# A change to a kernel

A Trainium2 kernel in raw Bass. Each change is traced through the code before it is run; then its result is given, and at the end why.

## The inputs

From the reference program:

~~~python
D_MODEL = 1024
BATCH = 1
SEQ = 1024
DEPTH = 2
DEC_BATCH = 8
DEC_SEQ = 8
PAST_LEN = 8192
PAGE_SIZE = 128
HEAD_DIM = 64
A_WIDTH = D_MODEL // 4
B_WIDTH = D_MODEL // 2
C_WIDTH = D_MODEL - A_WIDTH - B_WIDTH
A_HEADS = A_WIDTH // HEAD_DIM
B_HEADS = B_WIDTH // HEAD_DIM
B_KV_HEADS = B_HEADS // 2
C_HEADS = C_WIDTH // HEAD_DIM
MIX_WIDTH = A_WIDTH + B_WIDTH + C_WIDTH
IDX_HEADS = 8
IDX_DIM = 64
TOPK_MAX = 256
Q_BLOCK = 128
ROT_DIM = HEAD_DIM // 4
ROPE_THETA = 500000.0
MLSTM_CHUNK = 64
DECAY_LORA = 64
AAA_LORA = 64
GATE_LORA = 128
RWKV_LN_EPS = 64e-5
NORM_EPS = 1e-6
D_FF = ((8 * D_MODEL + 767) // 768) * 256
A_SPLITS = (A_WIDTH, A_WIDTH, A_WIDTH, A_WIDTH, 2 * A_HEADS)
B_SPLITS = (B_WIDTH, B_KV_HEADS * HEAD_DIM, B_KV_HEADS * HEAD_DIM,
            IDX_HEADS * IDX_DIM, IDX_DIM, IDX_HEADS)
C_SPLITS = (C_WIDTH, C_WIDTH, C_WIDTH, DECAY_LORA, AAA_LORA, GATE_LORA)
A_PROJ = sum(A_SPLITS)
B_PROJ = sum(B_SPLITS)
C_PROJ = sum(C_SPLITS)
~~~

The reference program's inputs, by name, type and shape:

~~~text
x_prompt: float32 [1, 1024, 1024]
x_sample: float32 [8, 8, 1024]
cache_k: float32 [2, 640, 128, 4, 64]
cache_v: float32 [2, 640, 128, 4, 64]
cache_idx_k: float32 [2, 640, 128, 64]
state_mlstm_C: float32 [2, 8, 4, 64, 64]
state_mlstm_n: float32 [2, 8, 4, 64]
state_mlstm_m: float32 [2, 8, 4]
state_rwkv_shift: float32 [2, 8, 1024]
state_rwkv_S: float32 [2, 8, 4, 64, 64]
page_table: int32 [8, 64]
norm_mix: float32 [2, 1024]
w_in: float32 [2, 1024, 3664]
mlstm_gate_b: float32 [2, 8]
mlstm_norm: float32 [2, 256]
rwkv_mu: float32 [2, 1024]
rwkv_w0: float32 [2, 256]
rwkv_w2: float32 [2, 64, 256]
rwkv_a0: float32 [2, 256]
rwkv_a2: float32 [2, 64, 256]
rwkv_g2: float32 [2, 128, 256]
rwkv_k_k: float32 [2, 256]
rwkv_k_a: float32 [2, 256]
rwkv_r_k: float32 [2, 4, 64]
rwkv_ln_w: float32 [2, 256]
rwkv_ln_b: float32 [2, 256]
w_out: float32 [2, 1024, 1024]
norm_ffn: float32 [2, 1024]
w_gate: float32 [2, 1024, 2816]
w_up: float32 [2, 1024, 2816]
w_down: float32 [2, 2816, 1024]
norm_final: float32 [1024]
~~~

## The kernel

This version passes the check below. Parts that the changes do not touch are left out, as marked.

~~~python
from contextlib import ExitStack
import math
import numpy as np
import concourse.bass as bass
from concourse import mybir
F32 = mybir.dt.float32
U32 = mybir.dt.uint32
I32 = mybir.dt.int32
BF16 = mybir.dt.bfloat16
ALU = mybir.AluOpType
ACT = mybir.ActivationFunctionType
AX = mybir.AxisListType.X
P = 128
D = 1024
KT = D // P
SEQ = 1024
# ... lines 17 to 19 left out
NS = DB * DT
NT = SEQ // P
TILES = NT + 1
ROWS = TILES * P
# ... lines 24 to 37 left out
DFF = 2816
FT = DFF // P
# ... lines 40 to 95 left out
def nth_load(t, par):
    return 8 * t + (8 if par else 16)
def walk_tiles(eng, step, tail=None):
    step(0, 0, behind=False)
# ... lines 100 to 106 left out
def stage_front(nc, l, io, sc, const):
    PR = 5
    SMALL = BIW0 + IH - BIK0 + 2 * AH
    IK, IQ, Q, KV = range(4)
    COLS = [None, BIQ0, B0, BK0, C0, C0 + 512, 0, 512]
    FIRST_C, FIRST_A = 4, 6
    ORDER = [NT] + list(range(NT))
    UNITS = [(IK, NT), (IQ, NT)] + [(c, t) for c in (IK, IQ) for t in range(NT)] + [(c, t) for c in range(Q, len(COLS)) for t in ORDER]
# ... lines 115 to 133 left out
    with Stage(nc) as st:
        nT = st.sb("nT", [P, KT, ROWS])
# ... lines 136 to 142 left out
        pr = [st.sb(f"proj{b}", [P, 512]) for b in range(PR)]
# ... lines 144 to 167 left out
        one = st.sb("one", [P, 1])
# ... lines 169 to 172 left out
        pp = [st.ps(f"pp{i}", [P, 512]) for i in range(2)]
# ... lines 174 to 180 left out
        (g_loaded, ws_loaded, angles, sumsq, root, normed, xT_psum, nT_ready, chunk_done, chunk_out, rotated, turned, turned_out, chain_s, fixed) = (st.sem(n) for n in (
            "g_loaded", "w_small_loaded", "angles_loaded", "sumsq", "root", "normed", "xT_psum", "nT_ready", "chunk_done", "chunk_out", "rotated", "turned", "turned_out", "dve_chain", "fixed"))
        w_loaded = [st.sem(f"w_loaded{b}") for b in range(2)]
        x_loaded = [st.sem(f"x_loaded{o}") for o in range(TILES)]
        stored = [st.sem(f"stored{b}") for b in range(PR)]
        t_stored = [st.sem(f"turned_stored{b}") for b in range(2)]
        (pages_l, idx_r, zeroed, i_loaded, iq_r, kt_p, kt_r, i_p, i_r, w_p, placed) = (st.sem(n) for n in (
# ... lines 188 to 191 left out
        with nc.Block() as block:
            @block.sync
            def _(sp):
# ... lines 195 to 198 left out
                def load_x(o):
                    sp.dma_start(x[o], sc["x"][ORDER[o] * P:(ORDER[o] + 1) * P, :]).then_inc(x_loaded[o], 16)
                def store_plain(u):
                    c, t = UNITS[u]
                    r, v, done = slice(t * P, (t + 1) * P), pr[u % PR], stored[u % PR]
                    if STORES[c]:
                        sp.wait_ge(chunk_out, u + 1)
# ... lines 206 to 216 left out
                def store_rotated(u):
                    c, t = UNITS[u]
                    r, v, done = slice(t * P, (t + 1) * P), pr[u % PR], stored[u % PR]
                    if c in (IK, KV):
                        sp.wait_ge(rotated, u + 1)
                    if c == IK:
# ... lines 223 to 225 left out
                def store_turned(u):
                    c, t = UNITS[u]
# ... lines 228 to 230 left out
                def all_stored(u):
                    for b in range(PR):
                        sp.wait_ge(stored[b], 16 * stores_on(b, u))
                def load_index():
                    sp.wait_ge(t_stored[0], 16)
                    sp.wait_ge(t_stored[1], 16)
                    sp.wait_ge(stored[0], 16 * STORES[IK])
# ... lines 238 to 246 left out
                def copy_kv():
                    all_stored(last_unit[KV])
                    for name, k in (("k", "k"), ("v", "v"), ("idx_k", "ik")):
                        flat = "o b t h d -> (o b t) (h d)" if name != "idx_k" else "o b t d -> (o b t) d"
                        sp.dma_start(io["p_" + name][bass.ds(l, 1)].rearrange(flat), sc[k][0:S, :]).then_inc(fixed, 16)
                        sp.dma_start(io["s_" + name][bass.ds(l, 1)].rearrange(flat), sc[k][S:S + NS, :]).then_inc(fixed, 16)
                def copy_shift():
# ... lines 254 to 256 left out
                    sp.dma_start(io["p_rwkv_shift"][bass.ds(l, 1)].rearrange("o b n -> (o b) n"), sc["pc"][S - 1:S, :]).then_inc(fixed, 16)
                    sp.dma_start(io["s_rwkv_shift"][bass.ds(l, 1)].rearrange("o b n -> (o b) n"),
# ... lines 259 to 296 left out
                sp.wait_ge(fixed, 160)
                for b in range(2):
                    sp.wait_ge(t_stored[b], 16 * NTURN // 2)
            @block.gpsimd
# ... lines 301 to 306 stand in the diff
                    if J >= RING:
                        pool.wait_ge(kt_p, J - RING + 1)
                    for f in range(2):
                        pool.indirect_dma_start(ring[J % RING][:, f, :, :].rearrange("p o d -> p (o d)"), None, table,
                                                bass.IndirectOffsetOnAxis(ap=idx[:, m, 2 * b + f:2 * b + f + 1], axis=0)).then_inc(got[J % RING], 16)
            @block.tensor
            def _(pe):
                def turn_in(o):
# ... lines 315 to 317 left out
                    for k in range(KT):
                        ins = pe.transpose(pt[k // 4][:, k % 4, :], xn[o % 2][:, k * P:(k + 1) * P], ident[:, :])
                        if k % 4 == 3:
                            ins.then_inc(xT_psum, 1)
                def slice_of(u, k0, k1):
# ... lines 323 to 329 stand in the diff
                    c, t = UNITS[u]
                    if c == IK:
                        pe.wait_ge(ws_loaded, 32)
                        pe.wait_ge(nT_ready, 2 * ORDER.index(t) + 2)
                    else:
                        pe.wait_ge(w_loaded[(c - 1) % 2], 16 * ((c - 1) // 2 + 1))
                    if u >= 2:
                        pe.wait_ge(chunk_out, u - 1)
                    n = len(pieces(u)) or 1
                    for i in range(n):
                        slice_of(u, KT * i // n, KT * (i + 1) // n)
                        if pieces(u):
                            piece(pieces(u)[i])
                def turn_out(u):
                    c, _ = UNITS[u]
                    pe.wait_ge(rotated, u + 1)
                    pe.wait_ge(turned_out, u)
                    v = qo[u % 2] if c in (IK, Q) else pr[u % PR]
# ... lines 348 to 385 left out
                def step(u):
                    if 2 <= u < TILES:
                        turn_in(u)
                    if u == START:
                        pe.wait_ge(nT_ready, 2 * TILES)
                        turn(0)
                        turn(1)
                        pe.wait_ge(iq_r, 1)
                    unit(u)
                    if u == ENDED:
                        weigh(NJ - 1)
                    k = u - COUNT0 - 1
                    if 0 <= k <= BITS:
                        pe.wait_ge(counted, k + 1)
                        pe.matmul(ptot[:, k:k + 1], pair, cnt[:, k:k + 1], start=True, stop=True).then_inc(total, 1)
                    elif k == BITS + 2:
                        pe.wait_ge(fin_c, 1)
                        pe.matmul(pfin[:, 0:2], pair, fin[:, :], start=True, stop=True)
                        pe.matmul(pfin[:, 2:3], below, fin[:, 1:2], start=True, stop=True).then_inc(fin_p, 1)
                    if 2 <= u < NTURN + 2:
                        turn_out(u - 2)
                turn_in(0)
                turn_in(1)
                for u in range(NU):
                    step(u)
# ... lines 411 to 414 left out
            def _(act):
                def square(o):
                    act.wait_ge(x_loaded[o], 16)
# ... lines 418 to 420 left out
                    act.wait_ge(sumsq, o + 1)
                    act.activation(stat[:, o, 1:2], stat[:, o, 0:1], ACT.Sqrt, bias=const["eps"][:, 0:1], scale=1.0 / D).then_inc(root, 1)
                def turn_in(o):
                    t = ORDER[o]
# ... lines 425 to 437 stand in the diff
                        act.wait_ge(w_p, J - 1)
                    if J < TURNED:
                        ins = act.activation(rl[J % 2][:, :], pi[J % 2][:, :], ACT.Relu, scale=HD ** -0.5)
                    else:
                        ins = act.activation(rl[J % 2][0:HD, 0:NS], pi[J % 2][0:HD, 0:NS], ACT.Relu, scale=HD ** -0.5)
                    ins.then_inc(i_r, 1)
                def copy_kt(J):
# ... lines 445 to 447 left out
                    act.activation(kt[J % 2][HD:P, :, :], pt[1][0:HD, :, :], ACT.Copy).then_inc(kt_r, 1)
# ... lines 449 to 452 left out
                def step(u):
                    if 1 <= u < TILES - 1:
                        square(u + 1)
                    if 2 <= u < TILES:
                        turn_in(u)
                    if u == START:
                        copy_kt(0)
                        copy_kt(1)
                    for J in pieces(u)[:-1]:
                        piece(J)
                    evict(u)
                    for J in pieces(u)[-1:]:
                        piece(J)
# ... lines 466 to 469 left out
                for u in range(NU):
                    step(u)
            @block.vector
            def _(dve):
# ... lines 474 to 478 left out
                def turn_in(o):
                    t = ORDER[o]
                    dve.wait_ge(xT_psum, 2 * o + 1)
                    dve.tensor_copy(nT[:, 0:4, t * P:(t + 1) * P], pt[0][:, :, :]).then_inc(nT_ready, 1)
                def rotate(u):
                    c, t = UNITS[u]
                    nh = (1, IH, BH, KVH)[c]
                    dve.wait_ge(rotated, u)
                    dve.wait_ge(chunk_out, u + 1)
                    v = pr[u % PR][:, 0:nh * HD].rearrange("p (h d) -> p h d", d=HD)
# ... lines 489 to 498 left out
                    if c in (IK, Q):
                        chain(ins)
                        dve.wait_ge(turned, max(u - 1, 0))
                        if c == IK:
                            for e in range(2):
                                ins = dve.tensor_copy(qo[u % 2][:, e * HD:(e + 1) * HD], pr[u % PR][:, 0:HD])
                        else:
                            q = pr[u % PR][:, :].rearrange("p (a e g d) -> p a g e d", a=2, e=2, g=2)
# ... lines 507 to 510 left out
                def turn_out(u):
                    n = TURNS[UNITS[u][0]]
# ... lines 513 to 516 left out
                def place_indices():
# ... lines 518 to 520 left out
                    dve.tensor_copy(pf[:, :], pages[:, :])
                    chain(dve.tensor_scalar(lq[:, :], const["lrow"][:, :], 1.0 / RUN, None, ALU.mult))
                    chain(dve.tensor_scalar(pf[:, :], pf[:, :], float(PAGE // RUN), lq[:, 0:1], ALU.mult, ALU.add))
                    for m in range(PIECES):
# ... lines 525 to 531 stand in the diff
                        r = slice(HD * f, HD * f + HD)
                        for e in range(2):
                            dve.tensor_copy(iq[r, :, f, :, :].rearrange("p b (j e) t -> p e j b t", e=2)[:, e], qa[r, e, :, :].rearrange("p j (b t) -> p j b t", t=DT))
                        dst = pk[r, :].rearrange("p (b x) -> p b x", x=P + DT)[:, :, f * NS:f * NS + DT]
# ... lines 536 to 574 left out
                def write_tables():
# ... lines 576 to 585 left out
                    n = slice(HALF, N)
# ... lines 587 to 602 left out
                def step(u):
                    if 1 <= u < TILES - 1:
                        norm(u + 1)
                    if 2 <= u < TILES:
                        turn_in(u)
                    if 1 <= u <= NTURN:
                        rotate(u - 1)
                    if u == START - 1:
                        lay_queries()
                    if u == START:
                        copy_kt(0)
                        copy_kt(1)
                    for J in pieces(u):
                        piece(J)
                    if u == ENDED:
                        place(PIECES)
                    if 2 <= u < NTURN + 2:
                        turn_out(u - 2)
                    k = u - COUNT0
                    if 0 <= k <= BITS:
                        select(k)
                    elif k == BITS + 1:
                        write_tables()
# ... lines 626 to 637 left out
def stage_mlstm(nc, l, io, sc, const):
    H1 = HD + 1
    CHAINED = 21
    def group(seqs, W, tiles, row0, tag):
        G, L = seqs, W // seqs
        with Stage(nc) as st:
# ... lines 644 to 736 left out
            def body(i):
# ... lines 738 to 753 left out
                with nc.Block() as block:
                    @block.sync
                    def _(sp):
                        def load(t):
                            sp.dma_start(a_s[t % 2][:, :], rows_at(sc["pa"], (i + t) * P + row0)).then_inc(a_loaded[t % 2], 16)
                        for t in range(1, min(T, 2)):
                            load(t)
                        for t in range(T):
# ... lines 762 to 764 left out
                            sp.dma_start(sc["y"][bass.ds((i + t) * P + row0, W), 0:AW], yo[t % 2][0:W, :]).then_inc(stored[t % 2], 16)
# ... lines 766 to 827 left out
                    def _(act):
                        def tile(t, b_):
# ... lines 830 to 832 left out
                            act.activation(qk[:, :, :], pq[:, :, 0:W], ACT.Copy).then_inc(qk_r, 1)
# ... lines 834 to 948 left out
            stored = st.sem("stored")
# ... lines 950 to 978 left out
def stage_rwkv(nc, l, io, sc, const):
    CHAINED = 30
    def group(seqs, W, tiles, row0, tag):
        G = seqs
        C = CHUNK if G == 1 else DT
        NC = W // C
# ... lines 985 to 987 left out
        with Stage(nc) as st:
# ... lines 989 to 1040 left out
            zeroed = st.sem("zeroed")
            turned = st.sem("turned")
            copied = st.sem("copied")
            with nc.Block() as block:
                @block.sync
                def _(sp):
# ... lines 1047 to 1056 left out
                    sp.wait_ge(zeroed, 1)
# ... lines 1058 to 1061 left out
                def _(dve):
                    dve.memset(wa2[:, :], 0.0).then_inc(zeroed, 1)
# ... lines 1064 to 1082 left out
            def body(i):
# ... lines 1084 to 1090 left out
                x_loaded, stored = ([st.sem(f"{n}{b}") for b in range(2)] for n in ("x_loaded", "stored"))
# ... lines 1092 to 1100 left out
                with nc.Block() as block:
                    @block.sync
                    def _(sp):
                        def load(t, b):
                            sp.dma_start(xs[b][:, :], rows_at(sc["pc"], (i + t) * P + row0)).then_inc(x_loaded[b], 16)
                            sp.dma_start(pvs[b][:, :], rows_at(sc["prev"], (i + t) * P + row0)).then_inc(x_loaded[b], 16)
                        for t in range(1, min(T, 2)):
                            load(t, t)
                        for t in range(T):
                            sp.wait_ge(y_r, t + 2)
                            sp.dma_start(sc["y"][bass.ds((i + t) * P + row0, W), AW + BW:D], yo[t % 2][0:W, :, :].rearrange("p h d -> p (h d)")).then_inc(stored[t % 2], 16)
# ... lines 1112 to 1115 left out
                    def _(act):
                        def tile(t, b):
# ... lines 1118 to 1124 left out
                            act.activation(lT[:, :, :], bk[0][:, 0:2 * W].rearrange("p (a t) -> p a t", a=2), ACT.Copy).then_inc(lora_T, 1)
                            act.wait_ge(lora_o, at(lora_o, 2))
                            act.activation(gg[0:W, :], bk[2][0:W, 0:CW], ACT.Copy).then_inc(g_out, 1)
# ... lines 1128 to 1137 left out
                            for n, b_ in enumerate((5, 6, 7, 0)):
                                act.wait_ge(tT_p, at(tT_p, n + 1))
                                act.activation(tT[:, n, :, :], hw(bk[b_], HD), ACT.Copy).then_inc(tT_r, 1)
# ... lines 1141 to 1240 left out
                    def _(dve):
                        def tile(t, b):
# ... lines 1243 to 1246 left out
                            if t:
                                dve.wait_ge(x_loaded[b], 32 * ((t + 1) // 2))
# ... lines 1249 to 1363 left out
            stored = st.sem("stored")
# ... lines 1365 to 1387 left out
    at = [0] * len(costs)
# ... lines 1389 to 1401 left out
def rwkv_strand(nc, st, l, io, sc, const, bk):
# ... lines 1403 to 1445 left out
    (loaded, zeroed, shifted, lora_in, lora_p, lora_T, lora_o, g_out, z_r, sig_r, ld_r, cum_p, ce_r, exp_r, dc_p, dc_r, ss_r, nrm_r, til_r, tT_p, tT_r, prod, prod_r) = (st.sem(n) for n in (
# ... lines 1447 to 1451 left out
    x_loaded, stored = ([st.sem(f"rw_{n}{b}") for b in range(2)] for n in ("x_loaded", "stored"))
# ... lines 1453 to 1467 left out
    def sync(sp):
        def load(t):
            b = t % 2
            sp.dma_start(xs[b][:, :], sc["pc"][t * P:(t + 1) * P, :]).then_inc(x_loaded[b], 16)
            sp.dma_start(pvs[b][:, :], sc["prev"][t * P:(t + 1) * P, :]).then_inc(x_loaded[b], 16)
        one = lambda n: layer(io[n], l)[0, :] if len(io[n].shape) == 2 else layer(io[n], l).rearrange("a b -> (a b)")
# ... lines 1474 to 1479 left out
        sp.wait_ge(zeroed, 1)
# ... lines 1481 to 1491 left out
        sp.wait_ge(y_r, NT)
        sp.dma_start(sc["y"][(NT - 1) * P:NT * P, AW + BW:D], yo[(NT - 1) % 2][:, :, :].rearrange("p h d -> p (h d)")).then_inc(stored[(NT - 1) % 2], 16)
# ... lines 1494 to 1496 left out
        for b in range(2):
            sp.wait_ge(stored[b], 8 * NT)
        yield
    def scalar(act):
        for t in range(NT):
# ... lines 1502 to 1509 left out
            act.activation(lT[:, :, :], bk[0][:, 0:2 * W].rearrange("p (a t) -> p a t", a=2), ACT.Copy).then_inc(lora_T, 1)
# ... lines 1511 to 1514 left out
            act.activation(gg[:, :], bk[2][:, 0:CW], ACT.Copy).then_inc(g_out, 1)
# ... lines 1516 to 1526 left out
            for n, b_ in enumerate((1, 2, 3, 0)):
                act.wait_ge(tT_p, at(tT_p, n + 1))
                act.activation(tT[:, n, :, :], hw(bk[b_], HD), ACT.Copy).then_inc(tT_r, 1)
# ... lines 1530 to 1533 left out
            for j in range(1, levels):
                act.wait_ge(Y_p, at(Y_p, j))
                act.activation(Y[:, :, :], hw(bk[2]), ACT.Copy).then_inc(Y_r, 1)
# ... lines 1537 to 1539 left out
            act.activation(U[:, :, :], hv(bk[1]), ACT.Copy).then_inc(U_r, 1)
            act.wait_ge(W_p, at(W_p, 1))
            act.activation(GT[:, :, :], hw(bk[3], HD), ACT.Copy).then_inc(W_r, 1)
            yield
            act.wait_ge(W_p, at(W_p, 2))
            act.activation(Wv[:, :, :], hv(bk[2]), ACT.Copy).then_inc(W_r, 1)
# ... lines 1546 to 1549 left out
            act.activation(y[:, :, :], hv(bk[0]), ACT.Copy).then_inc(y0_r, 1)
# ... lines 1551 to 1557 left out
    def tensor(pe):
# ... lines 1559 to 1647 left out
        pe.wait_ge(S_r, NC * NT)
        pe.wait_ge(y_r, NT)
# ... lines 1650 to 1653 left out
    def vector(dve):
# ... lines 1655 to 1657 left out
        dve.memset(wa2[:, :], 0.0).then_inc(zeroed, 1)
        dve.memset(ST[:, :, :], 0.0).then_inc(zeroed, 1)
        dve.wait_ge(zeroed, 2)
        dve.wait_ge(loaded, 16 * N_LOADED)
        for t in range(NT):
            at, b, x = counts(t), t % 2, xs[t % 2]
            chain = Chain(dve, chain_s, CHAINED * t)
            dve.wait_ge(x_loaded[b], 32 * (t // 2 + 1))
# ... lines 1666 to 1773 left out
def dsa_strand(nc, st, l, io, sc, const, bk):
# ... lines 1775 to 1801 left out
    pr = [area[:, 0, (2 + b) * SEQ:(3 + b) * SEQ] for b in range(2)]
    pT = [area[:, 1, b * SEQ:(b + 1) * SEQ] for b in range(2)]
    early = st.sb("early_bias", [P, 2 * P])
    one = st.sb("one", [P, 1])
# ... lines 1806 to 1825 left out
    stored = [st.sem(f"ds_stored{b}") for b in range(2)]
# ... lines 1827 to 1832 left out
    def sync(sp):
# ... lines 1834 to 1837 left out
        for n in range(1, len(costs)):
            if n == 8:
                sp.dma_start(kT[:, :, :], sc["kT"][:, :, 0:SEQ].rearrange("a p n -> p a n")).then_inc(k_loaded, 16)
            if n == len(IDX) + 24:
                sp.wait_ge(idx_p, chunk0[-1])
                sp.dma_start(qT[:, :, :], sc["qT"][:, :, 0:SEQ].rearrange("a p n -> p a n")).then_inc(k_loaded, 16)
                sp.dma_start(v[:, :, :], sc["v"][0:SEQ, :].rearrange("(t p) n -> p t n", p=P)).then_inc(k_loaded, 16)
# ... lines 1845 to 1849 left out
        for b in range(2):
            sp.wait_ge(stored[b], 8 * NT)
    def tensor(pe):
        def index(n):
            i, h = IDX[n]
            e = slice(HD * (h % 2), HD * (h % 2) + HD)
            for m, (c0, cw) in enumerate(seen(i)):
# ... lines 1857 to 1859 left out
                pe.matmul(bk[g % 4][:, 0:cw], iqT[e, h // 2, i * P:(i + 1) * P], ikT[e, c0:c0 + cw], start=True, stop=True).then_inc(idx_p, 1)
        def score(H):
# ... lines 1862 to 1864 left out
            for m, (c0, cw) in enumerate(seen(i)):
# ... lines 1866 to 1868 left out
                pe.matmul(bk[n % 2][:, 0:cw], qT[e, kv // 2 * 2 + g, i * P:(i + 1) * P], kT[e, kv // 2, c0:c0 + cw], start=True, stop=True).then_inc(s_p, 1)
# ... lines 1870 to 1912 left out
    def scalar(act):
        def relu(n):
# ... lines 1915 to 1917 left out
            for m, (c0, cw) in enumerate(seen(i)):
                g = chunk0[n] + m
                act.wait_ge(idx_p, g + 1)
                act.activation(rl[n % 2][:, c0:c0 + cw], bk[g % 4][:, 0:cw], ACT.Relu, scale=HD ** -0.5).then_inc(idx_r, 1)
# ... lines 1922 to 1924 left out
        def expo(H):
# ... lines 1926 to 1929 left out
            act.activation(pr[H % 2][:, 0:width(i)], s[H % 2][:, 0:width(i)], ACT.Exp, bias=mx[i % 2][:, 2, h:h + 1], scale=HD ** -0.5, accum_out=mx[i % 2][:, 3, h:h + 1]).then_inc(p_r, 1)
        def turned(H, m):
            i, h = HEADS[H]
            n = part0[H] + m
            c0, cw = seen(i)[m]
# ... lines 1935 to 1937 left out
            act.activation(pT[H % 2][:, c0:c0 + cw], pt[:, 0:cw], ACT.Copy).then_inc(pt_r, 1)
# ... lines 1939 to 1961 left out
    def vector(dve):
# ... lines 1963 to 2019 left out
        def mask_and_max(H):
# ... lines 2021 to 2025 left out
            for m, (c0, cw) in enumerate(seen(i)):
                n = part0[H] + m
                dve.wait_ge(s_p, n + 1)
                dve.tensor_tensor_reduce(s[H % 2][:, c0:c0 + cw], bk[n % 2][:, 0:cw], bias[:, c0:c0 + cw], 1.0, STRUCK, ALU.add, ALU.max, m_[:, m, h:h + 1]).then_inc(s_r, 1)
# ... lines 2030 to 2121 left out
def attend_strand(nc, st, l, io, sc, const, bk):
# ... lines 2123 to 2141 left out
    seen = st.sb("seen", [P, PAGE])
# ... lines 2143 to 2157 left out
    S = [st.sb(f"S{b}", [P, NKEY]) for b in range(2)]
# ... lines 2159 to 2169 left out
    (loaded, t_loaded, zeroed, turned_c, parted, pick_r, found_p, found_u, k_ready, bias_p, biased, q_r, kt_p, kt_r, qk, mx_r, e_r, pT_p, pd_r, v_used, o_p, y_r, chain_s) = (st.sem(n) for n in (
# ... lines 2171 to 2174 left out
    stored = [st.sem(f"at_stored{b}") for b in range(2)]
# ... lines 2176 to 2180 left out
    def sync(sp):
# ... lines 2182 to 2186 left out
        sp.dma_start(kn[:, :, :], sc["kT"][:, :, SEQ:SEQ + NS].rearrange("a p n -> p a n")).then_inc(loaded, 16)
        sp.dma_start(qs[:, :, :], sc["qT"][:, :, SEQ:SEQ + NS].rearrange("a p n -> p a n")).then_inc(loaded, 16)
        sp.dma_start(vn[:, :], sc["v"][SEQ:SEQ + NS, :]).then_inc(loaded, 16)
# ... lines 2190 to 2202 left out
    def gpsimd(pool):
        def rows_of(n, table, tiles, got, freed):
            if n >= RING:
                pool.wait_ge(freed, n - RING + 1)
            for f in range(2):
                pool.indirect_dma_start(tiles[n % RING][:, f, :], None, table,
                                        bass.IndirectOffsetOnAxis(ap=k_idx[:, n, f:f + 1], axis=0)).then_inc(got[n % RING], 16)
# ... lines 2210 to 2290 left out
    def scalar(act):
        def turn_in(n):
# ... lines 2293 to 2295 left out
            act.activation(kt[n % 2][:, :, :], pt[n % 2], ACT.Copy).then_inc(kt_r, 1)
# ... lines 2297 to 2308 left out
    def vector(dve):
# ... lines 2310 to 2382 left out
        dve.memset(pd[:, :, :], 0.0).then_inc(zeroed, 1)
        dve.wait_ge(zeroed, 1)
# ... lines 2385 to 2410 left out
def mlstm_strand(nc, st, l, io, sc, const, bk):
# ... lines 2412 to 2436 left out
    S = st.sb("m_scores", [P, AH, W])
# ... lines 2438 to 2464 left out
    a_loaded, stored = ([st.sem(f"ml_{n}{b_}") for b_ in range(2)] for n in ("a_loaded", "stored"))
    def sync(sp):
        def load(t):
            sp.dma_start(a_s[t % 2][:, :], sc["pa"][t * P:(t + 1) * P, :]).then_inc(a_loaded[t % 2], 16)
# ... lines 2469 to 2480 left out
        sp.wait_ge(y_r, NT)
        sp.dma_start(sc["y"][(NT - 1) * P:NT * P, 0:AW], yo[(NT - 1) % 2][:, :]).then_inc(stored[(NT - 1) % 2], 16)
# ... lines 2483 to 2488 left out
        for n in range(2):
            sp.wait_ge(stored[n], 8 * NT)
        yield
    def tensor(pe):
# ... lines 2493 to 2556 left out
        pe.wait_ge(c_r, NT)
        pe.wait_ge(nd_r, NT)
# ... lines 2559 to 2564 left out
    def scalar(act):
        for t in range(NT):
# ... lines 2567 to 2569 left out
            act.activation(qk[:, AH:2 * AH, :], pk, ACT.Copy).then_inc(k_r, 1)
# ... lines 2571 to 2580 left out
            act.activation(qk[:, 0:AH, :], pq, ACT.Copy).then_inc(q_r, 1)
# ... lines 2582 to 2695 left out
    return tile * NT + [2.0], sync, scalar, tensor, vector
# ... lines 2697 to 2718 left out
def stage_mix_out(nc, l, io, sc, const, nT):
    with Stage(nc) as st:
        w = st.sb("w_out", [P, KT, D])
# ... lines 2722 to 2726 left out
        yT = [st.sb(f"yT{b}", [P, KT, P]) for b in range(2)]
        stat = st.sb("stat", [P, TILES, 3])
        pm = [[st.ps(f"pm{b}{i}", [P, 512]) for i in range(2)] for b in range(2)]
        pt = [st.ps(f"pt{i}", [P, 4, P]) for i in range(4)]
        w_loaded, g_loaded, yT_psum, yT_ready, mixed, x_new, sumsq, root, chain_s, normed, nT_psum, nT_ready, stored = (st.sem(n) for n in (
            "w_loaded", "g_loaded", "yT_psum", "yT_ready", "mixed", "x_new", "sumsq", "root", "dve_chain", "normed", "nT_psum", "nT_ready", "stored"))
        y_loaded, x_loaded = ([st.sem(f"{n}{t}") for t in range(TILES)] for n in ("y_loaded", "x_loaded"))
        with nc.Block() as block:
            @block.sync
            def _(sp):
                def load(t):
                    sp.dma_start(y[:, t, :], sc["y"][t * P:(t + 1) * P, :]).then_inc(y_loaded[t], 16)
                    sp.dma_start(x[:, t, :], sc["x"][t * P:(t + 1) * P, :]).then_inc(x_loaded[t], 16)
                load(0)
                for k in range(0, KT, 4):
                    sp.dma_start(w[:, k:k + 4, :], layer(io["w_out"], l)[k * P:(k + 4) * P, :].rearrange("(k p) n -> p k n", p=P)).then_inc(w_loaded, 16)
                load(1)
                sp.dma_start(g[:, :], all_rows(layer(io["norm_ffn"], l)[0, :])).then_inc(g_loaded, 16)
                for t in range(2, TILES):
                    load(t)
                for t in range(TILES):
                    sp.wait_ge(x_new, 2 * t + 2)
# ... lines 2749 to 2751 left out
            def _(pe):
                ident = const["ident"][:, :]
                def turn_in(t):
                    pe.wait_ge(y_loaded[t], 16)
                    pe.wait_ge(yT_ready, 2 * t)
                    for k in range(KT):
# ... lines 2758 to 2760 left out
                def turn_out(t):
                    pe.wait_ge(normed, t + 1)
                    pe.wait_ge(nT_ready, 2 * t)
                    for k in range(KT):
# ... lines 2765 to 2768 left out
                pe.wait_ge(w_loaded, 32)
                for t in range(TILES):
                    if t + 1 < TILES:
                        turn_in(t + 1)
# ... lines 2773 to 2782 stand in the diff
            @block.scalar
            def _(act):
                def turn_in(t):
                    act.wait_ge(yT_psum, 2 * t + 2)
                    if t >= 2:
                        act.wait_ge(mixed, 2 * t - 2)
                    act.activation(yT[t % 2][:, 4:8, :], pt[1][:, :, :], ACT.Copy).then_inc(yT_ready, 1)
                def norm(t):
                    act.wait_ge(x_new, 2 * t + 2)
# ... lines 2792 to 2794 left out
                def turn_out(t):
                    act.wait_ge(nT_psum, 2 * t + 2)
                    act.activation(nT[:, 4:8, t * P:(t + 1) * P], pt[3][:, :, :], ACT.Copy).then_inc(nT_ready, 1)
# ... lines 2798 to 2807 left out
            def _(dve):
                chain = Chain(dve, chain_s)
                def turn_in(t):
                    dve.wait_ge(yT_psum, 2 * t + 1)
                    if t >= 2:
                        dve.wait_ge(mixed, 2 * t - 2)
                    dve.tensor_copy(yT[t % 2][:, 0:4, :], pt[0][:, :, :]).then_inc(yT_ready, 1)
# ... lines 2815 to 2819 left out
                    dve.scalar_tensor_tensor(out=xn[t % 2][:, :], in0=x[:, t, :], scalar=stat[:, t, 2:3], in1=g[:, :],
                                             op0=ALU.mult, op1=ALU.mult).then_inc(normed, 1)
                def add(t):
                    dve.wait_ge(x_loaded[t], 16)
# ... lines 2824 to 2830 stand in the diff
                turn_in(0)
                dve.wait_ge(g_loaded, 16)
                for t in range(TILES):
                    if t + 1 < TILES:
# ... lines 2835 to 2842 left out
LIVE = SEQ + NS
FF_COLS = ((0, 364), (364, 364), (728, LIVE - 728))
def ffn_up(nc, l, io, sc, const, nT, w_down, wd_loaded):
    NC = len(FF_COLS)
    with Stage(nc) as st:
        wb = [st.sb(f"wgu{b}", [P, 2, KT, P]) for b in range(2)]
# ... lines 2849 to 2851 left out
        h = [st.sb(f"hT{b}", [P, ROWS]) for b in range(2)]
# ... lines 2853 to 2857 left out
        stored = [st.sem(f"stored{b}") for b in range(2)]
        with nc.Block() as block:
            @block.sync
            def _(sp):
                def load(b, f):
                    for k, which in enumerate(("w_gate", "w_up")):
# ... lines 2864 to 2870 stand in the diff
                    sp.dma_start(w_down[:, k:k + 2, :], layer(io["w_down"], l)[k * P:(k + 2) * P, :].rearrange("(k p) n -> p k n", p=P)).then_inc(wd_loaded, 16)
                with sp.Fori(0, FT - 3, 2) as f:
                    for b in range(2):
                        store(b, f)
                        sp.wait_ge(stored[b], 8 * f + 16)
                        load(b, f + 2 + b)
                for b in range(2):
                    store(b, FT - 2)
                for b in range(2):
                    sp.wait_ge(stored[b], 8 * FT)
            @block.tensor
            def _(pe):
                with pe.Fori(0, FT - 1, 2) as f:
                    for b in range(2):
                        pe.wait_ge(w_loaded[b], 16 * f + 32)
                        for n, (c0, cw) in enumerate(FF_COLS):
                            pe.wait_ge(used, NC * f + NC * b + n + 1)
                            for which, bank, done in ((0, pg[n], gate_done), (1, pu[n], up_done)):
                                for k in range(KT):
                                    ins = pe.matmul(bank[:, 0:cw], wb[b][:, which, k, :], nT[:, k, c0:c0 + cw], start=(k == 0), stop=(k == KT - 1))
                                ins.then_inc(done, 1)
            @block.scalar
            def _(act):
                with act.Fori(0, FT - 1, 2) as f:
                    for m in range(2 * NC):
                        c0, cw = FF_COLS[m % NC]
                        act.wait_ge(gate_done, NC * f + m + 1)
                        act.wait_ge(used, NC * f + m + 2)
                        act.activation(e[m % 2][:, 0:cw], pg[m % NC][:, 0:cw], ACT.Exp, scale=-1.0).then_inc(exped, 1)
# ... lines 2900 to 2907 stand in the diff
                    for m in range(2 * NC):
                        c0, cw = FF_COLS[m % NC]
                        dve.wait_ge(exped, NC * f + m + 1)
                        chain(dve.tensor_scalar(sg[m % 2][:, 0:cw], e[m % 2][:, 0:cw], 1.0, None, ALU.add))
                        chain(dve.reciprocal(e[m % 2][:, 0:cw], sg[m % 2][:, 0:cw]))
                        dve.wait_ge(gate_out, NC * f + m + 1)
                        chain(dve.tensor_tensor(sg[m % 2][:, 0:cw], gate[m % 2][:, 0:cw], e[m % 2][:, 0:cw], ALU.mult))
                        dve.wait_ge(up_done, NC * f + m + 1)
                        dve.tensor_tensor(h[m // NC][:, c0:c0 + cw], pu[m % NC][:, 0:cw], sg[m % 2][:, 0:cw], ALU.mult).then_inc(used, 1)
def ffn_down(nc, l, io, sc, const, w, w_loaded):
    with Stage(nc) as st:
        h = [st.sb(f"hT{b}", [P, FT, P]) for b in range(2)]
        x = [st.sb(f"x_tile{b}", [P, D]) for b in range(2)]
        pm = [[st.ps(f"pm{b}{i}", [P, 512]) for i in range(2)] for b in range(2)]
        h_loaded, x_loaded, stored = ([st.sem(f"{n}{b}") for b in range(2)] for n in ("h_loaded", "x_loaded", "stored"))
        down = st.sem("down")
        x_new = st.sem("x_new")
        hT = sc["hT"].rearrange("f p n -> p f n")
# ... lines 2926 to 2948 stand in the diff
                    pe.wait_ge(h_loaded[b], nth_load(t, b))
                    for n in range(2):
                        for k in range(FT):
# ... lines 2952 to 2962 stand in the diff
                    dve.wait_ge(x_loaded[b], nth_load(t, b))
                    for n in range(2):
# ... lines 2965 to 2974 stand in the diff
        stage_mix_out(nc, l, io, sc, const, nT)
        with Stage(nc) as st:
            w = st.sb("w_down", [P, FT, D])
            wd_loaded = st.sem("w_down_loaded")
            ffn_up(nc, l, io, sc, const, nT, w, wd_loaded)
            ffn_down(nc, l, io, sc, const, w, wd_loaded)
def stage_final(nc, io, sc, const):
    with Stage(nc) as st:
# ... lines 2983 to 2986 left out
        g_loaded, sumsq, root, chain_s, normed, stored = (st.sem(n) for n in ("g_loaded", "sumsq", "root", "dve_chain", "normed", "stored"))
        x_loaded = [st.sem(f"x_loaded{t}") for t in range(TILES)]
        with nc.Block() as block:
            @block.sync
            def _(sp):
                for t in range(TILES):
                    sp.dma_start(x[:, t, :], sc["x"][t * P:(t + 1) * P, :]).then_inc(x_loaded[t], 16)
                sp.dma_start(g[:, :], all_rows(io["norm_final"])).then_inc(g_loaded, 16)
                for t in range(TILES):
                    sp.wait_ge(normed, t + 1)
                    out = io["y_prompt"].rearrange("b t n -> (b t) n")[t * P:(t + 1) * P, :] if t < NT else io["y_sample"].rearrange("b t n -> (b t) n")
                    sp.dma_start(out, o[0:P if t < NT else NS, t, :]).then_inc(stored, 16)
                sp.wait_ge(stored, 16 * TILES)
            @block.scalar
            def _(act):
                for t in range(TILES):
                    act.wait_ge(x_loaded[t], 16)
# ... lines 3004 to 3019 left out
OUTPUTS = [('y_prompt', (1, SEQ, D)), ('y_sample', (DB, DT, D))]
for _p, _b, _t in (('p', 1, SEQ), ('s', DB, DT)):
# ... lines 3022 to 3025 left out
def stage_start(nc, io, sc, const):
    with Stage(nc) as st:
        filled = st.sem("filled")
        laid = st.sem("laid")
        with nc.Block() as block:
# ... lines 3031 to 3037 left out
            def _(sp):
                sp.dma_start(sc["x"][0:SEQ, :], io["x_prompt"].rearrange("b t n -> (b t) n")).then_inc(laid, 16)
                sp.dma_start(sc["x"][SEQ:SEQ + NS, :], io["x_sample"].rearrange("b t n -> (b t) n")).then_inc(laid, 16)
# ... lines 3041 to 3044 left out
                sp.dma_start(sc["x"][SEQ + NS:ROWS, :], io["zeros"]).then_inc(laid, 16)
                sp.dma_start(sc["y"][SEQ + NS:ROWS, :], io["zeros"]).then_inc(laid, 16)
                sp.wait_ge(laid, 128)
def build(nc, io):
    sc = {}
    for name, shape in (("x", (ROWS, D)), ("pa", (ROWS, A_PROJ)), ("v", (ROWS, KVH * HD)), ("iw", (ROWS, IH)),
                        ("pc", (ROWS, C_PROJ)), ("prev", (ROWS + 1, C_PROJ)), ("k", (ROWS, KVH * HD)),
                        ("ik", (ROWS, HD)), ("turned", (11, P, ROWS)),
                        ("y", (ROWS, D)),
                        ("nT", (P, KT, ROWS)), ("hT", (FT, P, ROWS)),
                        ("ranks", (NS * NPAGES, PAGE)), ("page_counts", (NS, NPAGES + 1))):
        sc[name] = nc.dram_tensor("scratch_" + name, shape, F32).ap()
    for name, rows in (("qT", slice(0, 4)), ("kT", slice(4, 6)), ("iqT", slice(6, 10))):
        sc[name] = sc["turned"][rows]
# ... lines 3059 to 3091 left out
        same = (s // c == t // c)
# ... lines 3093 to 3155 left out
~~~

## The check

Each version is built for the chip and then run in the instruction-level simulator with its race detector on. The run must end, and the outputs must be finite and agree with the reference within bounds. A version can fail by a data race, a semaphore race, a deadlock, NaN or inf, wrong values, a read of memory that it has not written, or a refusal by the build. The simulator fills memory that was never written with NaN and refuses most reads of bytes that still belong to an earlier tile.

## Change 1, to the kernel above

~~~diff
--- before.py
+++ after.py
@@ -301,6 +301,7 @@
             def _(pool):
                 pool.memset(iq[:, :, :, :, :], 0.0).then_inc(zeroed, 1)
                 pool.memset(pk[:, :], 0.0).then_inc(zeroed, 1)
+                pool.memset(pr[1][:, :], 0.0).then_inc(zeroed, 1)
                 pool.wait_ge(idx_r, 1)
                 for J in range(TURNED):
                     m, b = J // DB, J % DB
@@ -323,7 +324,11 @@
                     c, t = UNITS[u]
                     w, cw = (ws, SMALL) if c == IK else (wb[(c - 1) % 2], 512)
                     for k in range(k0, k1):
-                        ins = pe.matmul(pp[u % 2][:, 0:cw], nT[:, k, t * P:(t + 1) * P], w[:, k, 0:cw], start=(k == 0), stop=(k == KT - 1))
+                        if t == NT and c != IK:
+                            for e in range(2):
+                                ins = pe.matmul(pp[u % 2][e * NS:(e + 1) * NS, 0:256], nT[:, k, SEQ:SEQ + NS], w[:, k, e * 256:(e + 1) * 256], start=(k == 0), stop=(k == KT - 1))
+                        else:
+                            ins = pe.matmul(pp[u % 2][:, 0:cw], nT[:, k, t * P:(t + 1) * P], w[:, k, 0:cw], start=(k == 0), stop=(k == KT - 1))
                     if k1 == KT:
                         ins.then_inc(chunk_done, 1)
                 def unit(u):
@@ -425,13 +430,18 @@
                     act.wait_ge(xT_psum, 2 * o + 2)
                     act.activation(nT[:, 4:8, t * P:(t + 1) * P], pt[1][:, :, :], ACT.Copy).then_inc(nT_ready, 1)
                 def evict(u):
-                    c, _ = UNITS[u]
+                    c, t = UNITS[u]
                     cw = SMALL if c == IK else 512
                     if u >= PR:
                         act.wait_ge(stored[u % PR], 16 * stores_on(u % PR, u - PR))
                         act.wait_ge(turned, min(u - PR + 1, NTURN))
                     act.wait_ge(chunk_done, u + 1)
-                    act.activation(pr[u % PR][:, 0:cw], pp[u % 2][:, 0:cw], ACT.Copy).then_inc(chunk_out, 1)
+                    if t == NT and c != IK:
+                        act.wait_ge(zeroed, 3)
+                        act.activation(pr[u % PR][0:NS, 0:256], pp[u % 2][0:NS, 0:256], ACT.Copy)
+                        act.activation(pr[u % PR][0:NS, 256:512], pp[u % 2][NS:P, 0:256], ACT.Copy).then_inc(chunk_out, 1)
+                    else:
+                        act.activation(pr[u % PR][:, 0:cw], pp[u % 2][:, 0:cw], ACT.Copy).then_inc(chunk_out, 1)
                 def relu(J):
                     act.wait_ge(i_p, J + 1)
                     if J >= 2:
@@ -525,7 +535,7 @@
                         ins = dve.tensor_scalar(idx[:, m, :], pf[:, :], const["sub"][:, m:m + 1], None, ALU.add)
                     ins.then_inc(idx_r, 1)
                 def lay_queries():
-                    dve.wait_ge(zeroed, 2)
+                    dve.wait_ge(zeroed, 3)
                     dve.wait_ge(i_loaded, 16 * (2 + 5 + 2 * IH))
                     chain(dve.tensor_scalar(iwc[:, 1, :], iwc[:, 0, :], IH ** -0.5, None, ALU.mult))
                     for f in range(2):
@@ -2773,10 +2783,16 @@
                     pe.wait_ge(yT_ready, 2 * t + 2)
                     if t >= 2:
                         pe.wait_ge(x_new, 2 * t - 2)
-                    for n in range(2):
+                    if t == NT:
                         for k in range(KT):
-                            ins = pe.matmul(pm[t % 2][n][:, :], yT[t % 2][:, k, :], w[:, k, n * 512:(n + 1) * 512], start=(k == 0), stop=(k == KT - 1))
-                        ins.then_inc(mixed, 1)
+                            for n in range(2):
+                                ins = pe.matmul(pm[t % 2][0][n * NS:(n + 1) * NS, :], yT[t % 2][:, k, 0:NS], w[:, k, n * 512:(n + 1) * 512], start=(k == 0), stop=(k == KT - 1))
+                        ins.then_inc(mixed, 2)
+                    else:
+                        for n in range(2):
+                            for k in range(KT):
+                                ins = pe.matmul(pm[t % 2][n][:, :], yT[t % 2][:, k, :], w[:, k, n * 512:(n + 1) * 512], start=(k == 0), stop=(k == KT - 1))
+                            ins.then_inc(mixed, 1)
                     if t >= 1:
                         turn_out(t - 1)
                 turn_out(TILES - 1)
@@ -2824,7 +2840,10 @@
                     for n in range(2):
                         dve.wait_ge(mixed, 2 * t + n + 1)
                         c = slice(n * 512, (n + 1) * 512)
-                        dve.tensor_tensor(x[:, t, c], pm[t % 2][n][:, :], x[:, t, c], ALU.add).then_inc(x_new, 1)
+                        if t == NT:
+                            dve.tensor_tensor(x[0:NS, t, c], pm[t % 2][0][n * NS:(n + 1) * NS, :], x[0:NS, t, c], ALU.add).then_inc(x_new, 1)
+                        else:
+                            dve.tensor_tensor(x[:, t, c], pm[t % 2][n][:, :], x[:, t, c], ALU.add).then_inc(x_new, 1)
                 def turn_out(t):
                     dve.wait_ge(nT_psum, 2 * t + 1)
                     dve.tensor_copy(nT[:, 0:4, t * P:(t + 1) * P], pt[2][:, :, :]).then_inc(nT_ready, 1)
@@ -2864,7 +2883,7 @@
                         sp.dma_start(wb[b][:, k, :, :], layer(io[which], l)[:, bass.ds(f * P, P)].rearrange("(k p) n -> p k n", p=P)).then_inc(w_loaded[b], 16)
                 def store(b, f):
                     sp.wait_ge(used, NC * f + NC * (b + 2))
-                    sp.dma_start(sc["hT"][bass.ds(f + b, 1), :, :].rearrange("o p n -> (o p) n"), h[b][:, :]).then_inc(stored[b], 16)
+                    sp.dma_start(sc["hT"][bass.ds(f + b, 1), :, :].rearrange("o p n -> (o p) n")[:, 0:LIVE], h[b][:, 0:LIVE]).then_inc(stored[b], 16)
                 load(0, 0)
                 load(1, 1)
                 for k in range(0, FT, 2):
@@ -2900,8 +2919,6 @@
                         act.activation(gate[m % 2][:, 0:cw], pg[m % NC][:, 0:cw], ACT.Copy).then_inc(gate_out, 1)
             @block.vector
             def _(dve):
-                for b in range(2):
-                    dve.memset(h[b][:, LIVE:ROWS], 0.0)
                 dve.memset(sg[0][:, 0:1], 0.0).then_inc(used, NC)
                 with dve.Fori(0, FT - 1, 2) as f:
                     chain = Chain(dve, chain_s, 9 * f)
@@ -2926,23 +2943,23 @@
         with nc.Block() as block:
             @block.sync
             def _(sp):
-                def load(t, b):
-                    sp.dma_start(h[b][:, :, :], hT[:, :, bass.ds(t * P, P)]).then_inc(h_loaded[b], 16)
+                def load(t, b, n=P):
+                    sp.dma_start(h[b][:, :, 0:n], hT[:, :, bass.ds(t * P, n)]).then_inc(h_loaded[b], 16)
                     sp.dma_start(x[b][:, :], rows_at(sc["x"], t * P)).then_inc(x_loaded[b], 16)
-                def step(t, b, more=True):
+                def step(t, b, more=P):
                     sp.wait_ge(x_new, 2 * t + 2)
                     sp.dma_start(rows_at(sc["x"], t * P), x[b][:, :]).then_inc(stored[b], 16)
                     sp.wait_ge(stored[b], nth_load(t, b))
                     if more:
-                        load(t + 2, b)
+                        load(t + 2, b, more)
                 load(0, 0)
                 load(1, 1)
                 with sp.Fori(0, TILES - 4, 2) as i:
                     step(i, 0)
                     step(i + 1, 1)
-                step(TILES - 3, 0)
-                step(TILES - 2, 1, more=False)
-                step(TILES - 1, 0, more=False)
+                step(TILES - 3, 0, more=NS)
+                step(TILES - 2, 1, more=0)
+                step(TILES - 1, 0, more=0)
             @block.tensor
             def _(pe):
                 def step(t, b):
@@ -2952,11 +2969,20 @@
                             ins = pe.matmul(pm[b][n][:, :], h[b][:, k, :], w[:, k, n * 512:(n + 1) * 512],
                                             start=(k == 0), stop=(k == FT - 1))
                         ins.then_inc(down, 1)
+                def samples(t, b):
+                    pe.wait_ge(h_loaded[b], nth_load(t, b))
+                    for k in range(FT):
+                        for n in range(2):
+                            ins = pe.matmul(pm[b][0][n * NS:(n + 1) * NS, :], h[b][:, k, 0:NS], w[:, k, n * 512:(n + 1) * 512],
+                                            start=(k == 0), stop=(k == FT - 1))
+                    ins.then_inc(down, 2)
                 pe.wait_ge(w_loaded, 16 * (FT // 2))
                 step(0, 0)
-                with pe.Fori(1, TILES - 1, 2) as i:
+                with pe.Fori(1, TILES - 3, 2) as i:
                     step(i, 1)
                     step(i + 1, 0)
+                step(TILES - 2, 1)
+                samples(TILES - 1, 0)
             @block.vector
             def _(dve):
                 def step(t, b):
@@ -2965,10 +2991,18 @@
                         dve.wait_ge(down, 2 * t + n + 1)
                         c = slice(n * 512, (n + 1) * 512)
                         dve.tensor_tensor(x[b][:, c], pm[b][n][:, :], x[b][:, c], ALU.add).then_inc(x_new, 1)
+                def samples(t, b):
+                    dve.wait_ge(x_loaded[b], nth_load(t, b))
+                    dve.wait_ge(down, 2 * t + 2)
+                    for n in range(2):
+                        c = slice(n * 512, (n + 1) * 512)
+                        dve.tensor_tensor(x[b][0:NS, c], pm[b][0][n * NS:(n + 1) * NS, :], x[b][0:NS, c], ALU.add).then_inc(x_new, 1)
                 step(0, 0)
-                with dve.Fori(1, TILES - 1, 2) as i:
+                with dve.Fori(1, TILES - 3, 2) as i:
                     step(i, 1)
                     step(i + 1, 0)
+                step(TILES - 2, 1)
+                samples(TILES - 1, 0)
 def stage_mix_ffn(nc, l, io, sc, const):
     with ExitStack() as ctx:
         nT = ctx.enter_context(nc.sbuf_tensor("nT", [P, KT, ROWS], F32, allow_name_mangling=True))
~~~

### Trace

1. Hunks in order.
 - Pool: adds a third memset, on `pr[1]`, incrementing `zeroed`.
 - `slice_of`: units with t == NT and c != IK write two 64-row, 256-column halves of `pp[u % 2]`.
 - `evict`: waits `zeroed` >= 3 and copies those halves to rows 0:64 of `pr[u % PR]`.
 - `lay_queries`: waits `zeroed` >= 3.
 - `stage_mix_out`: for t = 8, PE packs both halves into `pm[0][0]` and adds 2 to `mixed`; DVE adds into `x[0:NS]`.
 - `ffn_up`: stores columns 0:LIVE and drops the memset of `h`.
 - `ffn_down`: the last `h` load is 64 columns; loops are shortened; `samples` is added on PE and DVE.

2. Shapes. NS = DB*DT = 8*8 = 64, NT = 8, TILES = 9, ROWS = 1152, LIVE = 1088. Stationary operand `nT[:, k, 1024:1088]` is [128, 64]; moving is `w[:, k, e*256:(e+1)*256]`; output is partitions 0:64 or 64:128, 256 fp32 = 1 KiB, inside one bank. Start partition 64 is a legal column tile. All the chunks using this branch are 512 wide (`cw` is 512), and e = 0, 1 covers them.

3. Do the interleaved groups clear each other? In one bank, e = 0 starts at k = 0, then e = 1 starts at k = 0. The Trainium skill's PSUM page says the start flag clears bits over the bank times the quadrants written; e = 0 owns quadrants 0 and 1, e = 1 owns 2 and 3. Neither clears the other. Contraction is 128 rows for both, so no differing row tiles meet in the bank. Splitting k between `pieces` changes nothing, since k = 0 occurs only in the first slice. `ins` at k1 == KT is the e = 1 matmul; matmuls complete in program order, so `chunk_done` covers both halves.

4. Which units take the branch? UNITS: 0 = (IK, 8), 1 = (IQ, 8), 2..9 IK, 10..17 IQ, 18 = (Q, 8), 27 = (KV, 8), 36, 45, 54, 63 for the rest. Slots u % 5: 1, 3, 2, 1, 0, 4, 3. After the copies, rows 64:128 of the slot are not written. Who wrote them?
 - u = 1: slot 1 first use; the Pool memset of all 512 columns.
 - u = 18: slot 3, last written by u = 13, an IQ unit, full 512 columns.
 - u = 27: slot 2 by u = 22 (Q). u = 36: slot 1 by u = 31. u = 45: slot 0 by 40. u = 54: slot 4 by 49. u = 63: slot 3 by 58. All full width.
 Every byte is written and finite.

5. Is the memset ordered? ACT evict(1) waits for 3 and only Pool's three memsets are printed incrementing `zeroed`, so 3 means all are complete. DVE `rotate(1)` waits `chunk_out` >= 2, after ACT's wait, so it is ordered behind Pool. The Pool memsets precede `idx_r` and wait on nothing, so no cycle forms. The tuple holding `zeroed` is printed; any other wait on it lies in left-out lines and is not guessed at.

6. Could DVE rotate stale rows while someone still reads them? At u = 18, ACT first waits `stored` and `turned` for u - 5 = 13, then evicts; DVE waits `chunk_out` >= 19 and `rotated` >= 18. The stale rows inherit that order even without being overwritten. The two ACT copies sit on one strict FIFO queue and the second carries the increment; PE refills `pp` only after it. ACT reads PSUM 64:128 and writes SBUF 0:64; `copy_kt` does the mirror shift, `kt[HD:P]` from `pt[1][0:HD]`.

7. Do the now nonzero padding rows matter? Scratch rows 1088:1152 of `pa`, `pc`, `k`, `v` and `turned` hold stale prompt projections. Printed sample readers take `SEQ:SEQ + NS` (kn, qs, vn, `s_` outputs), or load a full tile but use `0:W`, as in `yo[t % 2][0:W]` and `gg[0:W, :]`. `y` padding is zeroed at start and the sample groups store W rows. Most of their bodies are left out; what is printed limits the use to W rows.

8. Mix out, t = 8: `pm[0][0]` was last read for t = 6; PE waits `x_new` >= 14, which is 2*6+2. Two groups in disjoint quadrants again. `mixed` goes 16 to 18; DVE waits 17 and 18, both met only after the last matmul, so no read meets a write in that bank. t = 7 leaves 16.

9. DVE operands there: `pm[0][0][64:128]` in PSUM with `x[0:64]` in SBUF. The quadrant hang and the back end's refusal concern two SBUF inputs; only one is in SBUF. Only one comes from PSUM, as required. Output and in1 coincide exactly. Rows 64:128 of `x` keep the loaded zeros; earlier their mixed `y` rows were zero too, so norm and store see the same values, ordered through `x_loaded` and then `x_new`.

10. `ffn_up`: are columns 1088:1152 of `h` or of `hT` read anywhere? The store stops at 1088. FF_COLS covers 0:1088, so all stored bytes are written. The removed memsets carried no increment; `used` still gets NC from the `sg` memset.

11. `ffn_down` loads: loop i = 0, 2, 4 runs steps 0..5, loading tiles 2..7 with n = 128. step(6) loads tile 8 with n = 64, columns 1024:1088, exactly the written range. Steps 7 and 8 have more = 0 and load nothing. Each load still adds 16: `h_loaded[0]` reaches 80 = nth_load(8, 0), and `h_loaded[1]` 64 = nth_load(7, 1).

12. PE and DVE loops: step 0, i = 1, 3, 5 run steps 1..6, then step(7, 1), samples(8, 0). Nine tiles. `down` = 16 after tile 7, then 18; DVE waits 18, adds 2 to `x_new`, giving 18 = SP's final wait. `pm[0][0]` reuse: the load of tile 8 follows `x_new` >= 14, so `h_loaded[0]` >= 80 implies tile 6 was read out. `samples` reads only `h[0][:, k, 0:64]`. Closed.

13. Weighing: the only growth is instructions, no tile. The riskiest access is the whole-tile rotate of `pr[1]` at u = 1, where rows 64:128 come only from Pool; `act.wait_ge(zeroed, 3)` before `chunk_out` closes it. Next is the interleaved accumulation in one bank, closed by the disjoint quadrants. What remains is unseen use of the stale padding and build rules on shifted partitions. The version is expected to pass.

Verdict before the run: it passes the check (chance of passing: 80 in 100).

### Result

The version passed the check. It also gave the right result on a Trainium2 chip.

## Why change 1 passed

A near version failed with a data race:

~~~text
RaceCondition: Serialization hazard (Pool instruction with Q7 core 4 writing SBUF partitions 64-79 then Pool instruction with Q7 core 0 writing SBUF partitions 64-79): the earlier instruction is Pool instruction #6 and engine Pool is only synchronized with Pool instructions through #4 when the current instruction issues; two Q7 cores both reading, or both writing, the same 16 SBUF partitions at the same time can corrupt data and hang the Pool engine (seen on trn2 hardware). Make the Pool engine wait for the earlier instruction's completion before it issues the current one.
Earlier instruction:
[cut]
~~~

From that version to this one:

~~~diff
--- before.py
+++ after.py
@@ -302,5 +302,5 @@
                 pool.memset(iq[:, :, :, :, :], 0.0).then_inc(zeroed, 1)
                 pool.memset(pk[:, :], 0.0).then_inc(zeroed, 1)
-                pool.memset(pr[1][NS:P, :], 0.0).then_inc(zeroed, 1)
+                pool.memset(pr[1][:, :], 0.0).then_inc(zeroed, 1)
                 pool.wait_ge(idx_r, 1)
                 for J in range(TURNED):
~~~

The change adds a third memset on Pool, with no wait between it and the two before it. That is its most fragile new access. The passing line is `pool.memset(pr[1][:, :], 0.0)`, which starts at partition 0 and spans 128. Partitions 64-79 then belong to core 4, as they do in the full-height memset before it, so each core meets its own partitions in order.

The near version wrote `pr[1][NS:P, :]` with NS = 64. Counted from start partition 64, its core 0 writes 64-79. The message reports that pair: core 4 writing 64-79 in Pool instruction #6, then core 0, with Pool synchronized only through #4. Which memset is #6 is not printed; `pk` is likely.

The deciding rule comes from the message and the settled core count. The Trainium skill's GPSIMD page adds that consecutive Pool instructions are no barrier between cores, though its warning is about stale reads.

The wider memset also covers rows 0:64, which ACT writes. `act.wait_ge(zeroed, 3)` orders that write after it, and rows 64:128 are finite before DVE's whole-tile `rotate(1)`.

The trace in hindsight. The forecast was right. Steps 4 and 5 decided most of it: the seven narrow units fall on slots 1, 3, 2, 1, 0, 4, 3, and only slot 1 at u = 1 needs the memset, ordered by `zeroed` >= 3. Recounts agree for `mixed` 18, `down` 18, `x_new` 18 and `h_loaded` 80 and 64.

Step 5 ordered Pool against ACT and DVE but did not test the new memset against the Pool memsets before it, the risk the near version exposes. Step 7 rested on left-out sample-stage bodies, and step 5 on left-out waits of `zeroed`; the pass and the right chip result settle both for these inputs, along with the shifted-partition doubt in step 13.

To carry over. When a change adds a Pool compute instruction with no wait after another, count the Q7 cores of each from its own start partition and check that no 16-partition group is read in both by different cores, or written in both by different cores. Do this besides checking the waits of the other engines.
